# A change to a kernel

A Trainium2 kernel in Tile. Each change is traced through the code before it is run; then its result is given, and at the end why.

## The inputs

From the reference program:

~~~python
D_MODEL = 1024
BATCH = 1
SEQ = 256
DEPTH = 2
CHUNK = 64
QBLK = 128
A_HEADS = 4
A_DQK = 64
A_DV = 2 * A_DQK
B_HEADS = 4
B_DH = 128
C_HEADS = 4
C_DK = 128
C_DV = 256
ROPE_BASE = 10000.0
N_BRANCH = 3
D_FF = 2816
CONV_W = 3
LN_EPS = 1e-5
ALPHA = (2 * DEPTH) ** 0.25
BETA = (8 * DEPTH) ** -0.25
SPLITS = (A_HEADS * 2 * A_DQK, A_HEADS * 2 * A_DQK, A_HEADS * A_DV,
          B_HEADS * B_DH, B_HEADS * B_DH, B_HEADS * B_DH, B_HEADS,
          C_HEADS * C_DK, C_HEADS * C_DK, C_HEADS * C_DV, C_HEADS * C_DV,
          N_BRANCH * D_MODEL)
D_IN = int(sum(SPLITS))
SPLIT_IDX = tuple(int(v) for v in np.cumsum(SPLITS)[:-1])
N_MIXERS = 2
N_EVEN = (DEPTH + 1) // 2
N_ODD = DEPTH // 2
ALPHA_2 = (2.0 * DEPTH) ** 0.25
BETA_INIT = (8.0 * DEPTH) ** -0.25
GDN_K_HEADS = 4
GDN_V_HEADS = 8
GDN_HEAD_K = 128
GDN_HEAD_V = 128
GDN_KDIM = GDN_K_HEADS * GDN_HEAD_K
GDN_VDIM = GDN_V_HEADS * GDN_HEAD_V
GDN_CONV = 4
GDN_CHUNK = 64
GDN_QKV = 2 * GDN_KDIM + GDN_VDIM
def setup_inputs(seed=0):
    out = dict(first_inputs(seed))
    for name, value in second_inputs(seed + 1).items():
        if name != "x":
            out[name + "_2"] = value
    return out
def setup_inputs(seed=0):
    import zlib
    import numpy as np
    out = dict(_drawn_inputs(seed))
    spreads = {}
    factors = {'b_in': 4.112,
     'lam_q1': 43.81,
     'lam_k1': 5.207,
     'lam_q2': 8.0,
     'lam_k2': 5.32,
     'g_diff': 8.0,
     'g_ret': 8.0,
     'b_conv': 8.0,
     'a_norm_w_2': 18.332,
     'b_b_in_2': 5.057,
     'b_sinks_2': 8.0,
     'rel_bias_2': 3.052}
    for name, (base, spread) in spreads.items():
        noise = np.random.default_rng([zlib.crc32(name.encode()), seed]).standard_normal(out[name].shape)
        drawn = base * np.exp(spread * noise) if base else spread * noise
        out[name] = __import__('jax').numpy.asarray(drawn.astype(out[name].dtype))
    for name, factor in factors.items():
        out[name] = (out[name] * factor).astype(out[name].dtype)
    return out
~~~

## The kernel

This version passes the check below. Parts that the changes do not touch are left out, as marked.

~~~python
import math
from contextlib import ExitStack, contextmanager, nullcontext
import numpy as np
import concourse.bass as bass
from concourse import mybir
from concourse.masks import make_identity
F32 = mybir.dt.float32
F32R = mybir.dt.float32r
U32 = mybir.dt.uint32
I32 = mybir.dt.int32
AF = mybir.ActivationFunctionType
ALU = mybir.AluOpType
# ... lines 13 to 17 left out
class K:
    def __init__(self, ctx, tc, nraw=5, nhl=4, nunit=18):
# ... lines 20 to 25 left out
        self.bg = []
        self.fresh = 0
        self.wait = 3
        self.mark = self.markA = self.pow = self.first_load = None
        self.const = ctx.enter_context(tc.tile_pool(name="const", bufs=1))
        self.raws.append((ctx.enter_context(tc.tile_pool(name="raw", bufs=nraw)), nraw))
        self.hls.append((ctx.enter_context(tc.tile_pool(name="hl", bufs=nhl)), nhl))
        self.ps = ctx.enter_context(tc.tile_pool(name="ps", bufs=1, space=PSUM))
        nc = self.nc
        self.ident = self.const.tile([128, 128], F32, name="ident")
        make_identity(nc, self.ident)
        self.ones = self.const.tile([128, 128], F32, name="ones")
        nc.vector.memset(self.ones, 1.0)
        self.nhalf = self.const.tile([128, 8], F32, name="nhalf")
        nc.vector.memset(self.nhalf, -0.5)
    def scope(self, ctx, nunit, nraw=0, nhl=0):
        tc = self.tc
        self.nunit = nunit
        self.raws, self.hls = self.raws[:1], self.hls[:1]
        if nraw:
            self.raws.append((ctx.enter_context(tc.tile_pool(name="raw2", bufs=nraw)), nraw))
        if nhl:
            self.hls.append((ctx.enter_context(tc.tile_pool(name="hl2", bufs=nhl)), nhl))
        self.act = ctx.enter_context(tc.tile_pool(name="act", bufs=1))
        self.sm = ctx.enter_context(tc.tile_pool(name="sm", bufs=2))
    def tick(self, n=1):
        for _ in range(n):
            if self.bg:
                self.bg.pop(0)()
    def later(self, f):
        self.fresh = 4
        self.bg = [lambda: None] * self.wait + [f] + self.bg
    def behind(self, f):
        def g():
            with self.pinned(self.mark):
                return f()
        return g
    @staticmethod
    def rotate(pools, n):
        n %= sum(b for _, b, *_ in pools)
        for p, b, *tags in pools:
            if n < b:
                return p, tags
            n -= b
    def unit(self, shape, name, dt=F32):
        n = int(np.prod(shape[1:]))
        t = self.act.tile([128, 1024], dt, tag="u", name=name, bufs=self.nunit)
        if len(shape) == 2:
            return t[:, :n]
        v = t[:, :n]
        if len(shape) == 3:
            return v.rearrange("p (a b) -> p a b", a=shape[1])
        return v.rearrange("p (a b c) -> p a b c", a=shape[1], b=shape[2])
    def xT(self):
        r = []
        for g in ("xh", "xl"):
            r.append([self.xp.tile([128, 1024], F32R, tag=g + q, name=g, bufs=1).rearrange("p (k n) -> p k n", k=4) for q in "01"])
        return tuple(r)
    def rawtile(self):
        t = self.rotate(self.raws, self.nraw)[0].tile([128, 2048], F32, tag="raw", name="raw")
        self.nraw += 1
        return t
    def load(self, src, k, n):
        t = self.rawtile()
        v = t[:, : k * n].rearrange("p (k n) -> p k n", k=k)
        self.last_load = self.nc.sync.dma_start(v, src)
        return v
    def split(self, raw, k, n):
        pool, tags = self.rotate(self.hls, self.nhl)
        self.nhl += 1
        th, tl = tags or ("wh", "wl")
        h = pool.tile([128, 1024], F32R, tag=th, name="wh")
        l = pool.tile([128, 1024], F32R, tag=tl, name="wl")
        hv = h[:, : k * n].rearrange("p (k n) -> p k n", k=k)
        lv = l[:, : k * n].rearrange("p (k n) -> p k n", k=k)
        if self.fresh > 2:
            for q in range(0, k, k // 2):
                qs = slice(q, q + k // 2)
                self.nc.scalar.activation(hv[:, qs], raw[:, qs], AF.Copy)
                with self.pinned(self.pow if self.fresh == 3 and q else None):
# ... lines 106 to 114 stand in the diff
        self.hiA = self.nc.scalar.activation(hi, src, AF.Copy)
        return self.nc.vector.tensor_tensor(lo, src, hi.bitcast(F32), op=ALU.subtract)
    def mm3(self, ps, xh, xl, wh, wl, start, stop):
        nc = self.nc
        nc.tensor.matmul(ps, xh, wh, start=start, stop=False)
        nc.tensor.matmul(ps, xh, wl, start=False, stop=False)
        self.last_mm = nc.tensor.matmul(ps, xl, wh, start=False, stop=stop)
    def transpose_tok(self, x, t, hi=None, lo=None, f32=None, nk=8):
        nc = self.nc
        for k0 in range(0, nk, 4):
            n = min(4, nk - k0)
            pt = self.ps.tile([128, 4, 128], F32, tag="ms", name="pt", bufs=3)
            for j in range(n):
                nc.tensor.transpose(pt[:, j, :], x[:, (k0 + j) * 128:(k0 + j + 1) * 128], self.ident)
            if hi is not None:
                self.hilo(hi[k0 // 4][:, :n, t * 128:(t + 1) * 128], lo[k0 // 4][:, :n, t * 128:(t + 1) * 128], pt[:, :n, :])
            if f32 is not None:
                nc.scalar.activation(f32[k0 // 4][:, :n, t * 128:(t + 1) * 128], pt[:, :n, :], AF.Copy)
    @contextmanager
    def after(self, marks):
        with self.pinned(marks[0]), self.pinned(marks[1]):
            yield
    def marks(self):
        return self.mark, self.markA
    def param(self, dst, src):
        if self.first_load is None:
            return self.nc.gpsimd.dma_start(dst, src)
        with self.pinned(self.first_load):
            return self.nc.sync.dma_start(dst, src)
    def pinned(self, ins):
        return self.tc.issue_after(ins.ins) if ins is not None else nullcontext()
    def scale_rows(self, rt, g, b):
        self.nc.vector.tensor_tensor(rt, rt, g, op=ALU.mult)
        self.nc.vector.tensor_tensor(rt, rt, b, op=ALU.add)
class Norm:
    def __init__(self, s, x, A, B, T=None, f32=None, mid=None):
        self.s, self.x, self.A, self.B, self.T, self.f32, self.mid = s, x, A, B, T, f32, mid
        self.st = [s.sm.tile([128, 2, 6], F32, tag="st", name="st") for _ in range(2)]
    def half(self, c, t):
        s, nc = self.s, self.s.nc
        nc.vector.bn_stats(self.st[t][:, c, :], self.x[:, t, c * 512:(c + 1) * 512])
        if c == 0:
            return
        mv = s.sm.tile([128, 2], F32, tag="mv", name="mv")
        nc.vector.bn_aggr(mv, self.st[t].rearrange("p a b -> p (a b)"))
        rs = s.sm.tile([128, 1], F32, tag="rs", name="rs")
        last = nc.vector.tensor_scalar_add(rs, mv[:, 1:2], EPS)
        s.pow = nc.gpsimd.tensor_tensor(rs, rs, s.nhalf[:, :1], op=ALU.pow)
        if t:
            with s.pinned(s.last_mm):
                self.transposes(0)
            self.affine(0)
            with s.pinned(last):
                self.low(0, 0)
            if self.mid:
                self.mid(self.f32)
        for h in range(2):
            xv = self.x[:, t, h * 512:(h + 1) * 512]
            last = nc.vector.tensor_scalar(xv, xv, mv[:, 0:1], rs, op0=ALU.subtract, op1=ALU.mult)
        if t:
            with s.pinned(last):
                self.low(0, 1)
            self.transposes(1)
            self.affine(1)
            for i in range(2):
                self.low(1, i)
    def transposes(self, t):
        s, nc = self.s, self.s.nc
        self.pt = []
        for k0 in (0, 4):
            pt = s.ps.tile([128, 4, 128], F32, tag="ms", name="pt", bufs=3)
            for j in range(4):
                nc.tensor.transpose(pt[:, j, :], self.x[:, t, (k0 + j) * 128:(k0 + j + 1) * 128], s.ident)
            self.pt.append(pt)
    def affine(self, t):
        s, nc, A, B = self.s, self.s.nc, self.A, self.B
        ts = slice(t * 128, (t + 1) * 128)
        self.h = []
        for i, pt in enumerate(self.pt):
            act = t == 0 or i == 1
            h = self.f32[i][:, :, ts] if self.f32 else s.act.tile([128, 4, 128], F32, tag="tmp", name="hT", bufs=4)
            for j in range(4):
                k = i * 4 + j
                if act:
                    s.markA = nc.scalar.activation(h[:, j, :], pt[:, j, :], AF.Identity, bias=B[:, k:k + 1], scale=A[:, k:k + 1])
                else:
                    s.markD = nc.vector.tensor_scalar(h[:, j, :], pt[:, j, :], A[:, k:k + 1], B[:, k:k + 1], op0=ALU.mult, op1=ALU.add)
            self.h.append(h)
            if self.T:
                hv = self.T[0][i][:, :, ts]
                if act:
                    s.markA = nc.scalar.activation(hv, h, AF.Copy)
                else:
                    nc.vector.tensor_copy(hv, h)
    def low(self, t, i):
        if self.T:
# ... lines 211 to 217 stand in the diff
    for ci, c in enumerate(chunks):
        ps = [s.ps.tile([128, 512], F32, tag="mm", name="gm", bufs=3) for _ in range(2)]
        wsrc = w(c)
        extra = rows(c) if rows is not None else None
        pieces = []
        for k0 in range(0, nk, 4):
            n = min(4, nk - k0)
            pieces.append((k0, n))
        tail = last_split if ci == len(chunks) - 1 else first_split if ci == 0 else 0
        main = pieces[:len(pieces) - tail]
        def mms(t, k0, n, wh, wl):
            for k in range(n):
                kk = k0 + k
                s.mm3(ps[t], xh[kk // 4][:, kk % 4, t * 128:(t + 1) * 128], xl[kk // 4][:, kk % 4, t * 128:(t + 1) * 128],
                      wh[:, k, :], wl[:, k, :], start=(kk == 0), stop=(kk == nk - 1))
        for k0, n in main:
            r = s.load(wsrc[:, k0:k0 + n, :], n, 512) if first is None else first
            first = None
            for q in range(0, n, 2):
                wh, wl = s.split(r[:, q:q + 2], 2, 512)
                for t in range(2):
                    mms(t, k0 + q, 2, wh, wl)
        tl = []
        for k0, n in pieces[len(pieces) - tail:]:
            r = s.load(wsrc[:, k0:k0 + n, :], n, 512)
            for q in range(0, n, 2):
                tl.append((k0 + q, 2) + s.split(r[:, q:q + 2], 2, 512))
        for t in range(2):
            for q in tl:
                mms(t, *q)
            evac(c, t, ps[t], extra)
        s.tick(2 if nk >= 8 else 1)
def gemm_T(s, xh, xl, wsrc, evac, ncol=256):
    nc = s.nc
    r = s.load(wsrc, 8, ncol)
    ps = s.ps.tile([128, 2, 256], F32, tag="mm", name="gt", bufs=3)
    for b in range(ncol // 128):
        wh, wl = s.split(r[:, :, b * 128:(b + 1) * 128], 8, 128)
        o = ps[:, b, :]
        for k in range(8):
            a = wh[:, k, :]
            nc.tensor.matmul(o, a, xh[k // 4][:, k % 4, :], start=(k == 0), stop=False)
            nc.tensor.matmul(o, a, xl[k // 4][:, k % 4, :], start=False, stop=False)
            nc.tensor.matmul(o, wl[:, k, :], xh[k // 4][:, k % 4, :], start=False, stop=(k == 7))
    evac(ps)
    s.tick()
class Block1:
    def __init__(self, s, a):
        self.s, self.a = s, a
        nc = s.nc
        A = s.act
        self.cst = A.tile([128, CW], F32, tag="cst", name="cst")
        o = 0
        def take(n):
            nonlocal o
            v = self.cst[:, o:o + n]
            o += n
            return v
        self.tri = take(256)
        self.maskB = take(256)
        self.Dm = take(1024).rearrange("p (h q) -> p h q", h=4)
        self.cos = take(128).rearrange("p (t d) -> p t d", t=2)
        self.sin = take(128).rearrange("p (t d) -> p t d", t=2)
        self.cT = A.tile([128, 8], F32, tag="cT", name="cT")
        nc.scalar.activation(self.cT, s.craw, AF.Silu)
        self.onesr = A.tile([128, 128], F32R, tag="onesr", name="onesr")
        nc.vector.tensor_copy(self.onesr, s.ones)
        self.bada = []
        for l in range(2):
            t = A.tile([128, 48], F32, tag="bada%d" % l, name="bada")
            nc.sync.dma_start(t, a["b_adaT"][l])
            self.bada.append(t)
        self.lnc = A.tile([128, 2, 2, 2, 8], F32, tag="lnc", name="lnc")
        nc.gpsimd.dma_start(self.lnc, a["lnc"])
        self.rowi = A.tile([1, 128], F32R, tag="rowi", name="rowi")
        self.keyi = A.tile([1, 64], F32R, tag="keyi", name="keyi")
        nc.vector.tensor_copy(self.rowi, self.maskrow())
        nc.vector.tensor_scalar(self.keyi, s.ones[0:1, :64], -1e30, None, op0=ALU.mult)
    def maskrow(self):
        nc, s = self.s.nc, self.s
        r = s.act.tile([1, 128], F32, tag="mr", name="mr")
        nc.gpsimd.memset(r[:, :64], 1.0)
        nc.gpsimd.memset(r[:, 64:], 0.0)
        return r
    def brow(self, src):
        t = self.s.act.tile([128, 512], F32, tag="brow", name="brow", bufs=2)
        self.s.param(t, src.to_broadcast([128, 512]))
        return t
    def ada_acc(self, l, j, h):
        s, nc, a = self.s, self.s.nc, self.a
        c = j * 2 + h
        acc = s.act.tile([128, 512], F32, tag="adac", name="adac", bufs=1)
        for p in range(2):
            r = s.load(a["w_ada"][l, c][:, p * 4:(p + 1) * 4, :], 4, 512)
            for k in range(4):
                kk = p * 4 + k
                if kk == 0:
                    nc.vector.tensor_scalar(acc, r[:, k, :], self.cT[:, kk:kk + 1], None, op0=ALU.mult)
                else:
                    nc.vector.scalar_tensor_tensor(acc, r[:, k, :], self.cT[:, kk:kk + 1], acc, op0=ALU.mult, op1=ALU.add)
        return acc
    def ada_first(self, j, h, col):
        s, nc, a = self.s, self.s.nc, self.a
        c = j * 2 + h
        acc = [s.act.tile([128, 512], F32, tag="tmp", name="adap", bufs=4) for _ in range(2)]
        pc = s.ps.tile([128, 4, 1], F32, tag="ms", name="pc", bufs=3)
        def add(w, v, start=False, stop=False):
            for q in range(4):
                nc.tensor.matmul(pc[:, q, :], w[:, q * 128:(q + 1) * 128], v, start=start and q == 0, stop=stop and q == 3)
        for p in range(2):
            r = s.load(a["w_ada"][0, c][:, p * 4:(p + 1) * 4, :], 4, 512)
            for k in range(4):
                ck = self.cT[:, p * 4 + k:p * 4 + k + 1]
                if k == 0:
                    nc.scalar.activation(acc[p], r[:, k, :], AF.Copy, scale=ck)
                elif k in PEK[p]:
                    add(r[:, k, :], ck, start=(p == 0 and k == PEK[0][0]))
                else:
                    nc.vector.scalar_tensor_tensor(acc[k % 2], r[:, k, :], ck, acc[k % 2], op0=ALU.mult, op1=ALU.add)
        nc.vector.tensor_tensor(acc[0], acc[0], acc[1], op=ALU.add)
        add(acc[0], s.ones[:, :1], stop=True)
        cv = col[:, h * 4:(h + 1) * 4]
        bv = self.bada[0][:, c * 4:(c + 1) * 4]
        nc.vector.scalar_tensor_tensor(cv, pc[:, :, 0], 1.0 if j == 1 else 0.0, bv, op0=ALU.add, op1=ALU.add)
    def ada_split(self, acc):
        s, nc = self.s, self.s.nc
        t = s.unit([128, 2, 512], "adahl", F32R)
        nc.scalar.activation(t[:, 0, :], acc, AF.Copy)
        nc.gpsimd.tensor_tensor(t[:, 1, :], acc, t[:, 0, :].bitcast(F32), op=ALU.subtract)
        return t
    def ada_row(self, l, j, h, t, row):
        s, nc, a = self.s, self.s.nc, self.a
        c = j * 2 + h
        b = self.brow(a["b_ada"][l:l + 1, c * 512:(c + 1) * 512])
        pm = s.ps.tile([128, 512], F32, tag="ms", name="pm", bufs=3)
        nc.tensor.matmul(pm, self.onesr, t[:, 0, :], start=True, stop=False)
        nc.tensor.matmul(pm, self.onesr, t[:, 1, :], start=False, stop=True)
        nc.vector.tensor_tensor(row[:, h * 512:(h + 1) * 512], pm, b, op=ALU.add)
    def ada_col(self, l, j, h, t, col):
        s, nc = self.s, self.s.nc
        c = j * 2 + h
        pc = s.ps.tile([128, 4, 2], F32, tag="ms", name="pc", bufs=3)
        for q in range(4):
            qs = slice(q * 128, (q + 1) * 128)
            if len(t.shape) == 2:
                nc.tensor.matmul(pc[:, q, :], t[:, qs], s.ones[:, :2], start=True, stop=True)
            else:
                nc.tensor.matmul(pc[:, q, :], t[:, 0, qs], self.onesr[:, :2], start=True, stop=False)
                nc.tensor.matmul(pc[:, q, :], t[:, 1, qs], self.onesr[:, :2], start=False, stop=True)
        cv = col[:, h * 4:(h + 1) * 4]
        bv = self.bada[l][:, c * 4:(c + 1) * 4]
        if j in (1, 4):
            nc.vector.scalar_tensor_tensor(cv, pc[:, :, 0], 1.0, bv, op0=ALU.add, op1=ALU.add)
        else:
            nc.vector.tensor_tensor(cv, pc[:, :, 0], bv, op=ALU.add)
    def ada_tasks(self, l, j, dst):
        s, out, accs = self.s, [], {}
        fin = self.ada_row if j in (2, 5) else self.ada_col
        def acc(h):
            accs[h] = self.ada_split(self.ada_acc(l, j, h))
        for h in range(2):
            out.append((s.behind(lambda h=h: acc(h)), lambda h=h: fin(l, j, h, accs[h], dst)))
        return out
    def background(self, tasks, space):
        q = []
        rest = [lambda: None] * space
        for i, (f, g) in enumerate(tasks):
            q.append(f)
            q.extend(rest)
            if i:
                q.append(tasks[i - 1][1])
        q.append(tasks[-1][1])
        self.s.bg.extend(q)
    def col(self, name):
        return self.s.sm.tile([128, 8], F32, tag="col", name=name, bufs=12)
    def lncols(self, l, i):
        return self.lnc[:, l, i, 0, :], self.lnc[:, l, i, 1, :]
    def lnrows(self, l, i):
        s, a = self.s, self.a
        g = s.unit([128, 1024], "lng")
        b = s.unit([128, 1024], "lnb")
        s.nc.gpsimd.dma_start(g, a["ln_g"][l, i:i + 1, :].to_broadcast([128, 1024]))
        s.nc.gpsimd.dma_start(b, a["ln_b"][l, i:i + 1, :].to_broadcast([128, 1024]))
        return g, b
    def fuse(self, l, i, sc1, sh):
        nc = self.s.nc
        g, b = self.lncols(l, i)
        A, B = self.col("A"), self.col("B")
        nc.vector.tensor_tensor(B, b, sc1, op=ALU.mult)
        nc.vector.tensor_tensor(B, B, sh, op=ALU.add)
        nc.vector.tensor_tensor(A, g, sc1, op=ALU.mult)
        return A, B
    def lam(self, l):
        s, nc, a = self.s, self.s.nc, self.a
        lam_init = 0.8 - 0.6 * math.exp(-0.3 * l)
        v = s.sm.tile([128, 256], F32, tag="lamv", name="lamv", bufs=1)
# ... lines 414 to 424 stand in the diff
        return nl
    def mixer(self, l, xh, xl):
# ... lines 427 to 433 stand in the diff
        with s.pinned(s.mark):
            nc.vector.tensor_scalar(bTq, bT[:, 8:12], SQB, None, op0=ALU.mult)
        gd = A.tile([128, 512], F32, tag="gd", name="gd")
        s.param(gd, a["g_diff"][l:l + 1, :].to_broadcast([128, 512]))
        with s.pinned(s.mark):
            nc.vector.tensor_scalar(gd, gd, 1.0 - lam_init, None, op0=ALU.mult)
        wN = lambda c: a["w_in_N"][l, c]
        bN = lambda c: self.brow(a["b_in_N"][l:l + 1, c * 512:(c + 1) * 512])
        def evT(dst, base, scale=None):
            def f(i):
                def ev(ps):
                    for b in range(2):
                        j = 2 * i + b
                        o = dst[j // 4][:, j % 4, :]
                        if scale is not None and j < 4:
                            nc.scalar.activation(o, ps[:, b, :], AF.Identity, bias=bTq[:, j:j + 1], scale=scale)
                        else:
                            nc.scalar.activation(o, ps[:, b, :], AF.Identity, bias=bT[:, base + j:base + j + 1])
                return ev
            return f
        def qk(name):
            return [s.unit([128, 4, 256], name + "q"), s.unit([128, 4, 256], name + "k")]
        av = s.unit([128, 2, 512], "av")
        def evv(dst):
            def ev(c, t, ps, b):
                nc.vector.tensor_tensor(dst[:, t, :], ps, b, op=ALU.add)
# ... lines 460 to 465 stand in the diff
        ya = self.attn_a(aT, av, nl, gd)
        bqk = qk("b")
        for i in range(4):
            gemm_T(s, xh, xl, a["w_in_T"][l, 4 + i], evT(bqk, 8, SQB)(i))
        bv = s.unit([128, 2, 512], "bv")
        gemm_tok(s, xh, xl, wN, 8, evv(bv), [1], rows=bN)
        logf, Fq = self.forget(l, xh, xl)
        yh, yl = self.yT(ya, 4)
        m = [s.unit([128, 1024], "m") for _ in range(2)]
        self.merge(l, 0, xh, xl, yh, yl, m, wN, bN)
        cT = qk("c")
        gemm_tok(s, xh, xl, wN, 8, self.ev_rot(cT), [2, 3], rows=bN)
        cv = [s.unit([128, 1024], "cv") for _ in range(2)]
        def ev_cv(c, t, ps, b):
            nc.vector.tensor_tensor(cv[t][:, (c - 4) * 512:(c - 3) * 512], ps, b, op=ALU.add)
        gemm_tok(s, xh, xl, wN, 8, ev_cv, [4, 5], rows=bN)
        yb = self.attn_b(bqk, bv, logf, Fq)
        yh, yl = self.yT(yb, 4)
        self.merge(l, 1, xh, xl, yh, yl, m, wN, bN)
        gs = [s.unit([128, 1024], "gs") for _ in range(2)]
        def ev_cg(c, t, ps, b):
            j = c - 6
            v = gs[t][:, j * 512:(j + 1) * 512]
            nc.vector.tensor_tensor(v, ps, b, op=ALU.add)
            nc.scalar.activation(v, v, AF.Silu)
            g = self.brow(a["g_ret"][l:l + 1, j * 512:(j + 1) * 512])
            nc.vector.tensor_tensor(v, v, g, op=ALU.mult)
        gemm_tok(s, xh, xl, wN, 8, ev_cg, [6, 7], rows=bN)
        yc = self.attn_c(cT, cv, gs)
        sig = [None, None]
        for h in range(2):
            sig[h] = self.gate(l, 2, h, xh, xl, wN, bN)
        yh, yl = self.yT(yc, 8)
        self.merge(l, 2, xh, xl, yh, yl, m, wN, bN, sig)
        mh = [s.unit([128, 4, 256], "mh", F32R) for _ in range(2)]
        ml = [s.unit([128, 4, 256], "ml", F32R) for _ in range(2)]
        for t in range(2):
            s.transpose_tok(m[t], t, mh, ml)
        return mh, ml
    def gate(self, l, br, h, xh, xl, wN, bN):
        s, nc = self.s, self.s.nc
        sg = s.unit([128, 2, 512], "sig")
        def ev(c, t, ps, b):
            nc.vector.tensor_tensor(sg[:, t, :], ps, b, op=ALU.add)
            nc.scalar.activation(sg[:, t, :], sg[:, t, :], AF.Sigmoid)
        gemm_tok(s, xh, xl, wN, 8, ev, [8 + br * 2 + h], rows=bN)
        return sg
    def merge(self, l, br, xh, xl, yh, yl, m, wN, bN, sig=None):
        s, nc, a = self.s, self.s.nc, self.a
        wname = ("w_pa", "w_pb", "w_pc")[br]
        nk = (4, 4, 8)[br]
        for h in range(2):
            sg = sig[h] if sig is not None else self.gate(l, br, h, xh, xl, wN, bN)
            def ev(c, t, ps, b):
                mv = m[t][:, h * 512:(h + 1) * 512]
                if br == 0:
                    nc.vector.tensor_tensor(mv, ps, sg[:, t, :], op=ALU.mult)
                else:
                    tmp = s.act.tile([128, 512], F32, tag="tmp", name="mtmp", bufs=4)
                    nc.vector.tensor_tensor(tmp, ps, sg[:, t, :], op=ALU.mult)
                    nc.vector.tensor_tensor(mv, mv, tmp, op=ALU.add)
            gemm_tok(s, yh, yl, lambda c: a[wname][l, c], nk, ev, [h])
    def yT(self, y, nk):
        s = self.s
        yh = [s.unit([128, 4, 256], "yh", F32R) for _ in range(nk // 4)]
        yl = [s.unit([128, 4, 256], "yl", F32R) for _ in range(nk // 4)]
        for t in range(2):
            s.transpose_tok(y[t], t, yh, yl, nk=nk)
        return yh, yl
    def attn_a(self, aT, av, nl, gd):
        s, nc = self.s, self.s.nc
        y = (lambda u: [u[:, 0, :], u[:, 1, :]])(s.unit([128, 2, 512], "ya"))
        sc = 64 ** -0.5
        for t in range(2):
            kw = 128 * (t + 1)
            po = s.ps.tile([128, 4, 128], F32, tag="ms", name="po", bufs=3)
            for hp in range(2):
                p, sm = [], []
                for m in range(2):
                    r = slice(m * 64, (m + 1) * 64)
# ... lines 546 to 555 left out
                    for j in range(2):
                        nc.scalar.activation(pm[:, j, :kw], S[:, j, :kw], AF.Exp, bias=mx[:, j:j + 1], scale=sc, accum_out=su[:, j:j + 1])
# ... lines 558 to 560 left out
                nc.vector.tensor_scalar(sm[1], sm[1], nl, None, op0=ALU.mult)
# ... lines 562 to 576 left out
    def pv(self, p, t, v, out):
# ... lines 578 to 582 left out
        nc.scalar.activation(pT[:, :t + 1, :], pt[:, :t + 1, :], AF.Copy)
        for kt in range(t + 1):
            nc.tensor.matmul(out, pT[:, kt, :], v(kt), start=(kt == 0), stop=(kt == t))
    def forget(self, l, xh, xl):
# ... lines 587 to 591 left out
        with s.after(s.marks()):
# ... lines 593 to 602 left out
        nc.vector.scalar_tensor_tensor(logf, z, 0.0, nax, op0=ALU.min, op1=ALU.subtract)
        Fq = s.act.tile([128, 2, 4], F32, tag="Fq", name="Fq")
        for t in range(2):
            fp = s.ps.tile([128, 4], F32, tag="ms", name="fp", bufs=3)
            nc.tensor.matmul(fp, self.tri[:, :128], logf[:, t, :], start=True, stop=(t == 0))
            if t == 1:
                nc.tensor.matmul(fp, s.ones, logf[:, 0, :], start=False, stop=True)
            nc.vector.tensor_copy(Fq[:, t, :], fp)
        nlf = s.unit([128, 2, 4, 128], "nlf")
        for t in range(2):
            for h in range(4):
                nc.vector.tensor_scalar(nlf[:, t, h, :], s.ones, logf[:, t, h:h + 1], -1.0, op0=ALU.mult, op1=ALU.mult)
# ... lines 615 to 638 left out
    def ev_rot(self, cT):
        s, nc = self.s, self.s.nc
        def ev(c, t, ps, b):
# ... lines 642 to 652 left out
            nc.vector.tensor_tensor(r[:, :, 0, :], r[:, :, 0, :], u[:, :, 0, :], op=ALU.subtract)
# ... lines 654 to 658 left out
            nc.scalar.activation(cT[c - 2][:, :, t * 128:(t + 1) * 128], pt, AF.Copy)
        return ev
    def attn_c(self, cT, cv, gs):
        s, nc = self.s, self.s.nc
        y = [s.unit([128, 1024], "yc") for _ in range(2)]
        for h in range(4):
# ... lines 665 to 683 left out
            for t in range(2):
                yv = y[t][:, hs]
                nc.vector.tensor_scalar(yv, po[:, t, :], mv[:, t, 0:1], rs[:, t:t + 1], op0=ALU.subtract, op1=ALU.mult)
                nc.vector.tensor_tensor(yv, yv, gs[t][:, hs], op=ALU.mult)
        return y
    def ffn(self, l, xh, xl):
# ... lines 690 to 694 left out
        for i in range(11):
# ... lines 696 to 700 left out
            for b in range(2):
                j = 2 * i + b
                nc.scalar.activation(cv[:, b, :], u[:, b, :], AF.Identity, bias=wc[:, j, 3:4], scale=wc[:, j, 2:3])
# ... lines 704 to 726 left out
    def run(self, x, nxt):
# ... lines 728 to 732 left out
        for h in range(2):
# ... lines 734 to 747 left out
            for k in range(4):
                kk = h * 4 + k
                pk_ = xp[kk // 2][:, kk % 2, :]
                if k % 2:
                    nc.scalar.activation(hs[:, k, :], pk_, AF.Identity, bias=sh[:, kk:kk + 1], scale=sc[:, kk:kk + 1])
                else:
                    nc.vector.tensor_scalar(hs[:, k, :], pk_, sc[:, kk:kk + 1], sh[:, kk:kk + 1], op0=ALU.mult, op1=ALU.add)
            for q in range(2):
                qs = slice(2 * q, 2 * q + 2)
                s.mark = s.hilo(xh[h][:, qs, :], xl[h][:, qs, :], hs[:, qs, :])
# ... lines 758 to 760 left out
        for l in range(2):
# ... lines 762 to 768 left out
            s.mark0 = s.marks()
# ... lines 770 to 781 left out
def small_T(s, xh, xl, wh, wl, n, bias):
# ... lines 783 to 792 left out
    else:
        nc.scalar.activation(zs, o, AF.Copy)
# ... lines 795 to 823 left out
class Block2:
# ... lines 825 to 855 left out
    def resid(self, i, j, xh, xl, w, nk, x, transposed=True, mid=None, part=None):
# ... lines 857 to 862 left out
        T = s.xT() if transposed else None
# ... lines 864 to 880 left out
        with s.pinned(s.pow):
# ... lines 882 to 885 left out
        with s.pinned(s.markD):
            s.scale_rows(x[:, 1, :], g, b)
        return xT
    def gdn(self, xh, xl):
# ... lines 890 to 897 left out
        def conv(i, dst):
            def ev(u):
                cv = s.act.tile([128, 2, 256], F32, tag="tmp", name="cvg", bufs=4)
                for b in range(2):
                    j = 2 * i + b
                    nc.scalar.activation(cv[:, b, :], u[:, b, :], AF.Copy, scale=wc[:, j, 3:4])
# ... lines 904 to 919 left out
        def norms(src):
# ... lines 921 to 928 left out
            nc.scalar.activation(sn, pn[:4, :], AF.Copy)
# ... lines 930 to 961 left out
        for t in range(2):
            d = s.act.tile([128, 8, 64], F32, tag="tmp", name="dg", bufs=4)
            nc.vector.tensor_tensor(d, pf[t], gcum[:, t, :, None].to_broadcast([128, 8, 64]), op=ALU.subtract)
# ... lines 965 to 987 left out
        with s.pinned(ready):
# ... lines 989 to 1001 left out
        for i in (0, 1):
            with s.pinned(ready if i else None):
# ... lines 1004 to 1019 left out
        with s.pinned(s.last_mm):
# ... lines 1021 to 1024 left out
        for t in range(2):
            for g in range(2):
# ... lines 1027 to 1030 left out
                nc.scalar.activation(nw[t][:, gr[g], :], pw, AF.Copy)
            for g in range(2):
# ... lines 1033 to 1036 left out
                nc.scalar.activation(vn[t][:, gr[g], :], pu, AF.Copy)
# ... lines 1038 to 1043 left out
        def chunk(c):
# ... lines 1045 to 1059 left out
            if c < 3:
                for g in range(2):
# ... lines 1062 to 1067 left out
                    else:
                        nc.scalar.activation(sn[:, gr[g], :], pst, AF.Copy)
# ... lines 1070 to 1080 left out
        def outs(t):
            sq = s.sm.tile([128, 8], F32, tag="sqo", name="sqo")
            sqs.append(sq)
            for g in range(2):
# ... lines 1085 to 1089 left out
                if t == 0:
                    nc.scalar.activation(ov[:64], p2[:64], AF.Copy)
# ... lines 1092 to 1123 left out
    def gates(self, xh, xl):
# ... lines 1125 to 1129 left out
        with s.after(s.mark0):
# ... lines 1131 to 1140 left out
        with s.after(s.marks()):
# ... lines 1142 to 1162 left out
        nc.vector.tensor_tensor(egl, pg[:, 2:4, :], gc, op=ALU.subtract)
# ... lines 1164 to 1173 left out
    def inverse_diag(self, A):
# ... lines 1175 to 1195 left out
        for j in range(31):
# ... lines 1197 to 1199 left out
            g.tensor_tensor(X[:, j + 1:, :w], X[:, j + 1:, :w], tv, op=ALU.subtract)
# ... lines 1201 to 1213 left out
    def inverse_merge(self, A, U):
        s, nc = self.s, self.s.nc
        T = s.unit([128, 2, 8, 32], "Tg")
# ... lines 1217 to 1220 left out
        for t in range(2):
# ... lines 1222 to 1224 left out
            for p in range(2):
# ... lines 1226 to 1228 left out
                nc.scalar.activation(Q[lo], pq[lo], AF.Copy)
            for p in range(2):
# ... lines 1231 to 1233 left out
                nc.scalar.activation(U[t][lo, :, 64 * p + 32:64 * p + 64], pu[lo], AF.Copy, scale=-1.0)
# ... lines 1235 to 1268 left out
    def swa_params(self):
# ... lines 1270 to 1273 left out
        with s.pinned(s.mark):
# ... lines 1275 to 1278 left out
        with s.pinned(s.mark):
            nc.vector.tensor_scalar(nsink, sink, -1.0, None, op0=ALU.mult)
        self.swa_par = bT, bq, sink, nsink
    def swa(self, xh, xl, dr, fill):
# ... lines 1283 to 1299 left out
        def ev_q(i):
            def ev(ps):
                for b in range(2):
                    j = 2 * i + b
                    nc.scalar.activation(qT[j // 4][:, j % 4, :], ps[:, b, :], AF.Identity, bias=bq[:, j:j + 1], scale=0.125)
            return ev
        es0 = s.sm.tile([128, 1], F32, tag="es0", name="es0", bufs=1)
        with s.pinned(s.markA):
# ... lines 1308 to 1319 left out
        for i in range(10):
# ... lines 1321 to 1326 left out
            if i >= 2:
                with s.pinned(st[min(i, 7)]["last"]):
# ... lines 1329 to 1358 left out
    def turn(self, c):
# ... lines 1360 to 1362 left out
        for par in range(2):
# ... lines 1364 to 1368 left out
            nc.scalar.activation(pT[:, :t + 1], pt[:, :t + 1], AF.Copy)
# ... lines 1370 to 1389 left out
    def run1(self, x, T):
        a = self.a
        y = self.gdn(*T)
        T = self.resid(0, 0, *y, lambda c: a["gdn_out"][c], 8, x)
# ... lines 1394 to 1438 left out
class Router:
# ... lines 1440 to 1463 left out
    def route(self):
        s, nc = self.s, self.s.nc
        lgT, lg, mx, mi, mf, w, s1, s2, sel, rk, gate = self.lgT, self.lg, self.mx, self.mi, self.mf, self.w, self.s1, self.s2, self.sel, self.rk, self.gate
        nc.scalar.activation(lgT, self.pl[:8, :], AF.Copy)
# ... lines 1468 to 1482 left out
        nc.tensor.matmul(rp[:, 1, :], s.ones, sel[:, 0, :], start=False, stop=True)
        nc.tensor.matmul(rp[:, 2, :], s.ones, sel[:, 0, :], start=True, stop=False)
        nc.tensor.matmul(rp[:, 2, :], s.ones, sel[:, 1, :], start=False, stop=True)
        last = nc.vector.scalar_tensor_tensor(rk, rp[:, 0:2, :], 1.0, sel, op0=ALU.add, op1=ALU.mult)
        with s.pinned(last):
            nc.vector.reduce_max(self.cmax, rp[:, 2, :], axis=AX.X)
            nc.vector.tensor_copy(self.cint, self.cmax)
            nc.vector.tensor_tensor(w[:, :, 0:1], mx[:, :, 1:2], mx[:, :, 0:1], op=ALU.subtract)
# ... lines 1491 to 1497 left out
        s.mark = last
def moe(s, x, xT, a, out, router):
    nc, tc = s.nc, s.tc
    E = 8
    acc = [s.unit([128, 1024], "acc") for _ in range(2)]
    for t in range(2):
        nc.gpsimd.memset(acc[t], 0.0)
# ... lines 1505 to 1508 left out
    def expert(e, base, ein=None):
# ... lines 1510 to 1527 left out
        nc.scalar.activation(PT, pt, AF.Copy)
# ... lines 1529 to 1564 left out
        for t in range(2):
            for h in range(2):
# ... lines 1567 to 1569 left out
                av = acc[t][:, h * 512:(h + 1) * 512]
# ... lines 1571 to 1586 left out
    for t in range(2):
        for h in range(2):
            hs = slice(h * 512, (h + 1) * 512)
            nc.vector.scalar_tensor_tensor(acc[t][:, hs], x[:, t, hs], ALPHA, acc[t][:, hs], op0=ALU.mult, op1=ALU.add)
        rt = acc[t]
# ... lines 1592 to 1599 left out
        nc.vector.tensor_scalar(rt, rt, mv[:, 0:1], rs, op0=ALU.subtract, op1=ALU.mult)
# ... lines 1601 to 1603 left out
def block(tc, a, out):
    nc = tc.nc
    with ExitStack() as ctx:
# ... lines 1607 to 1612 left out
        with ExitStack() as c1:
            s.scope(c1, 18)
            b1 = Block1(s, a)
            T = b1.run(x, b1.lncols(1, 1))
# ... lines 1617 to 1624 left out
def pack1(i):
# ... lines 1626 to 1636 left out
    T = np.r_[0:1024, 1536:2560]
# ... lines 1638 to 1644 left out
    o["lam"] = f(np.concatenate([i["lam_q1"], i["lam_k1"], i["lam_q2"], i["lam_k2"]], 1))
# ... lines 1646 to 1699 left out
~~~

## The check

Each version is built for the chip and then run in the instruction-level simulator with its race detector on. The run must end, and the outputs must be finite and agree with the reference within bounds. A version can fail by a data race, a semaphore race, a deadlock, NaN or inf, wrong values, a read of memory that it has not written, or a refusal by the build. The simulator fills memory that was never written with NaN and refuses most reads of bytes that still belong to an earlier tile. Tile gives a tile its slot at its first write; tiles of one tag take their slots in the order in which the code first writes them, while other ready work may be reordered; a deadlock over slots is found when the kernel is built. The race detector takes semaphore waits and drains, with what follows from them, as order. Queue order serves between TensorE's matmuls and transposes, except in the row-tile case below; on another engine it does not order a compute instruction's write after an earlier compute instruction's read, whatever the distance. It also counts as data races, when nothing orders them, two engines on one PSUM bank and 32-partition quadrant, reads included; two matmuls from different row tiles of one tiling mode into one bank and quadrant; and two Pool instructions in which different Q7 cores both read or both write the same 16 partitions, the cores being counted from each operand's start partition. A wait on an engine's compute instruction covers its earlier compute instructions. Most reads of SBUF or PSUM bytes last written under another tensor's name are refused, padding included.

## Change 1, to the kernel above

~~~diff
--- before.py
+++ after.py
@@ -106,9 +106,9 @@
                     self.nc.gpsimd.tensor_tensor(lv[:, qs], raw[:, qs], hv[:, qs].bitcast(F32), op=ALU.subtract)
         else:
             with self.pinned(self.markA if self.fresh else None):
-                self.nc.scalar.activation(hv, raw, AF.Copy)
+                self.lastA = self.nc.scalar.activation(hv, raw, AF.Copy)
             with self.pinned(self.mark if self.fresh else None):
-                self.nc.vector.tensor_tensor(lv, raw, hv.bitcast(F32), op=ALU.subtract)
+                self.lastD = self.nc.vector.tensor_tensor(lv, raw, hv.bitcast(F32), op=ALU.subtract)
         self.fresh = max(0, self.fresh - 1)
         return hv, lv
     def hilo(self, hi, lo, src):
@@ -211,7 +211,7 @@
             ts = slice(t * 128, (t + 1) * 128)
             hv, lv = self.T[0][i][:, :, ts], self.T[1][i][:, :, ts]
             self.s.mark = self.s.nc.vector.tensor_tensor(lv, self.h[i], hv.bitcast(F32), op=ALU.subtract)
-PEK = ((1, 2, 3), (3,))
+PEK = ((1, 2), ())
 SQB = 128 ** -0.5
 def gemm_tok(s, xh, xl, w, nk, evac, chunks, rows=None, last_split=0, first=None, first_split=0):
     nc = s.nc
@@ -414,11 +414,11 @@
         s.param(v, a["lam"][l:l + 1, :].to_broadcast([128, 256]))
         v = v.rearrange("p (m x d) -> p m x d", m=2, x=2)
         pr = s.sm.tile([128, 2, 64], F32, tag="lamp", name="lamp", bufs=1)
-        with s.pinned(s.mark):
+        with s.pinned(s.lastD):
             nc.vector.tensor_tensor(pr, v[:, :, 0, :], v[:, :, 1, :], op=ALU.mult)
         e = s.sm.tile([128, 2], F32, tag="lame", name="lame", bufs=1)
         nc.vector.reduce_sum(e, pr, axis=AX.X)
-        with s.after(s.marks()):
+        with s.after((s.lastD, s.lastA)):
             nc.scalar.activation(e, e, AF.Exp)
         nl = s.sm.tile([128, 1], F32, tag="nlam", name="nlam", bufs=1)
         nc.vector.scalar_tensor_tensor(nl, e[:, 1:2], -lam_init, e[:, 0:1], op0=ALU.add, op1=ALU.subtract)
@@ -427,7 +427,6 @@
         s, nc, a = self.s, self.s.nc, self.a
         A = s.act
         lam_init = 0.8 - 0.6 * math.exp(-0.3 * l)
-        nl = self.lam(l)
         bT = s.sm.tile([128, 16], F32, tag="bT", name="bT")
         s.param(bT, a["b_in_T"][l])
         bTq = s.sm.tile([128, 4], F32, tag="bTq", name="bTq")
@@ -460,6 +459,7 @@
             return ev
         gemm_tok(s, xh, xl, wN, 8, evv(av), [0], rows=bN, first=self.early)
         self.early = None
+        nl = self.lam(l)
         aT = qk("a")
         for i in range(4):
             gemm_T(s, xh, xl, a["w_in_T"][l, i], evT(aT, 0)(i))
~~~

### Trace

1. The hunks in order.
 - `split`: the `else` branch now stores `self.lastA` (ScalarE copy into `hv`) and `self.lastD` (VectorE subtract into `lv`). No operand changes.
 - `PEK` goes from `((1, 2, 3), (3,))` to `((1, 2), ())`. It is read in `ada_first`, which touches tag `tmp` (4 slots, `acc[0]`, `acc[1]`), the PSUM tile `pc` (tag `ms`) and the raw loads.
 - `lam`: pins go from `s.mark` and `s.marks()` to `s.lastD` and `(s.lastD, s.lastA)`.
 - `mixer`: `nl = self.lam(l)` moves from the top to just after the first `gemm_tok`. Tags are `lamv`, `lamp`, `lame`, `nlam`, each with one slot.

2. Are `lastA` and `lastD` set before `lam` reads them? The `gemm_tok` for chunk 0 has nk = 8, two pieces of 4, each split at q = 0 and 2, hence four `split` calls. If `later` has just set `fresh = 4`, calls one and two see 4 and 3 and take the `fresh > 2` branch. Calls three and four see 2 and 1 and take the `else`. With `fresh` at 0, all four do. Both attributes exist by then, and closures run by `tick` follow the splits.

3. Can the new pins make a cycle? `issue_after` adds an edge only from instructions on the engine of the named instruction. `lastD` precedes the multiply on VectorE and `lastA` precedes the Exp on ScalarE. Both come from already traced splits, which do not depend on `nl`. No cycle arises here.

4. Is `nl` ready for its reader? Its first printed user is `self.attn_a(aT, av, nl, gd)`, after four `gemm_T` calls. `lam` is called before those. `evv` and `evT` do not read it. For l = 1 the single slots are rewritten after layer 0's `attn_a`, and Tile orders that from its tracked accesses. This closes.

5. PSUM flags in `ada_first` with the new `PEK`. For p = 0, k = 1 gives `start=(p == 0 and k == PEK[0][0])` = True, passed on only at q = 0. k = 2 adds with no start. For p = 1 no k is in `()`. Then `add(acc[0], s.ones[:, :1], stop=True)` ends the group. The start at q = 0 clears the bank's bits, so columns 1 to 3 overwrite at their first write and then accumulate, as the Trainium skill's PSUM page states. The flags hold.

6. Who writes each accumulator first? The old table, by hand:
 - p = 0: k = 0 writes `acc[0]` through `activation(acc[p], ...)`; k = 1, 2, 3 go to `add`.
 - p = 1: k = 0 writes `acc[1]`; k = 1 updates `acc[1]`; k = 2 updates `acc[0]`; k = 3 goes to `add`.
 Each accumulator is initialised before any update.

7. The new table:
 - p = 0: k = 0 writes `acc[0]`; k = 1 and 2 go to `add`.
 - p = 0, k = 3: 3 is not in `(1, 2)`, so the `else` runs `scalar_tensor_tensor(acc[k % 2], r[:, k, :], ck, acc[k % 2], ...)` with k % 2 = 1. It takes `acc[1]` as an input.
 - p = 1: k = 0 writes `acc[1]`; k = 1 and 3 update it; k = 2 updates `acc[0]`.
 Does anything write `acc[1]` before p = 0, k = 3? The list comprehension only calls `tile()`, which writes nothing, and the only `activation(acc[p], ...)` so far had p = 0. So 128 x 512 fp32 are read with no write under that tile's name. The slot holds either never-written bytes or an earlier `tmp` tile's data.

8. Would the arithmetic survive even if the read were tolerated? At p = 1, k = 0 the ScalarE copy overwrites `acc[1]` whole, so any NaN from step 7 is wiped, and the product for contraction block 3 is lost with it. The column of shift or scale would miss one of eight blocks, which is a finite error. That effect lies downstream of the read.

9. Is `ada_first` reached? Its call is in lines left out. It is the function that uses layer 0's `w_ada` and the only printed user of `PEK`, and `run` visibly consumes `sc` and `sh` in its `h` loop before the mixer. The call itself is not visible.

10. Weighing: the moves of `lam` and the new pins close. The p = 0, k = 3 update reads `acc[1]` before its first write on every schedule, since no schedule supplies an earlier writer. The lost term ranks after it. The forecast is a refusal over a read of unwritten or foreign tile bytes, in the start-up modulation step.

Verdict before the run: it reads memory that it has not written, or goes out of bounds (chance of passing: 3 in 100).

### Result

The version read memory that it had not written, or went out of bounds.

~~~text
RuntimeError: Attempt to read data for sbuf tensor adap_119 (id: 30) accessed memory that's uninitialized
~~~

## Trying a fix

Step 7 found this fault. The message's `adap_119` (id: 30) carries the name "adap" from `ada_first`, so it is an accumulator tile, and step 7 singles out `acc[1]`. The repair must send the update at p = 0, k = 3 to the accumulator already written, `acc[0]`.

~~~diff
--- before.py
+++ after.py
@@ -334,5 +334,5 @@
                     add(r[:, k, :], ck, start=(p == 0 and k == PEK[0][0]))
                 else:
-                    nc.vector.scalar_tensor_tensor(acc[k % 2], r[:, k, :], ck, acc[k % 2], op0=ALU.mult, op1=ALU.add)
+                    nc.vector.scalar_tensor_tensor(acc[p * (k % 2)], r[:, k, :], ck, acc[p * (k % 2)], op0=ALU.mult, op1=ALU.add)
         nc.vector.tensor_tensor(acc[0], acc[0], acc[1], op=ALU.add)
         add(acc[0], s.ones[:, :1], stop=True)
~~~

With p = 0 the index is always 0, so k = 3 updates `acc[0]` after its k = 0 copy. With p = 1 the parity choice stays, and `acc[1]` is first written by its own k = 0 copy. All eight blocks enter the sum once, and `PEK` is kept. No tile or slot is added. The remaining risk is a second fault in the moved `lam` or its pins, hidden so far by the early stop; steps 3 and 4 make it small. Chance of passing: 93 in 100.

The patched version passed the check.

The run confirms that the patch cures the fault: no accumulator is read before its first write, and `PEK` keeps its new entries. The try's "The repair must send the update" is too strong, since a scaled copy into `acc[1]` at p = 0, k = 3 would also supply a first write, provided that p = 1, k = 0 then updates `acc[1]` instead of overwriting it. The patch gives up the second accumulator in that half. The pins and the moved `lam` passed only together with it; the patched version was not run on a chip.

## Why change 1 failed

The deciding rule, from the check, is that most reads, a VectorE input such as this one included, need an earlier write under the same tile's name. Before the change, `PEK = ((1, 2, 3), (3,))` protected the `else` line: every nonzero k of p = 0 went to `add`, so both accumulators had their k = 0 copy before any update.

A chip would be harmed too (not run): the product of block 3 is lost and the modulation column is wrong, as the code settles.

The trace in hindsight. The forecast was right. Step 7 decided it by running p = 0, k = 3 by hand; step 6 had shown why the old table was safe. Step 7 left open whether the slot held unwritten bytes or an earlier `tmp` tile's data; the message says "uninitialized". Step 8's lost product is real; the patched version keeps that product.

Step 9 overstates with "It is the function that uses layer 0's `w_ada`": `ada_acc` reads `a["w_ada"][l, c]` and may be given l = 0. The step also rested on a call in left-out lines; the tile that the message names confirms that the function ran. Step 4, on `lam`, was not tested in the simulator by the first result; the patched version keeps the hunks of steps 2 to 4 and passed with them.

To carry over. When a table that routes loop terms between matmuls and accumulators changes, list for each accumulator its first write and first read in loop order, especially where initialisation is tied to one loop index and accumulation to another.
